# A change to a kernel

A Trainium2 kernel in raw Bass. Each change is traced through the code before it is run; then its result is given, and at the end why.

## The inputs

From the reference program:

~~~python
D_MODEL = 1024
BATCH = 1
SEQ = 256
DEPTH = 2
GRID_W = 64
CTX_LEN = 256
HEAD_DIM = 64
AXIS_DIM = HEAD_DIM // 2
ROPE_THETA = 10000.0
EPS = 1e-6
Q_BLOCK = 128
N_MOD = 6
GLA_HEADS = 4
GLA_DK = 64
GLA_DV = 128
GLA_GATE_RANK = 16
GLA_GATE_NORM = 16.0
GLA_CHUNK = 64
ATT_HEADS = 8
ATT_KV_HEADS = 2
SWA_HEADS = 16
SWA_KV_HEADS = 2
SWA_WINDOW = 128
MOE_GROUPS = 4
MOE_EXPERTS_PER_GROUP = 4
MOE_TOPK = 2
D_EXPERT = 256
EVEN_WIDTHS = (GLA_HEADS * GLA_DK, GLA_HEADS * GLA_DK, GLA_HEADS * GLA_DV, GLA_HEADS * GLA_DV,
               2 * GLA_GATE_RANK, ATT_HEADS * HEAD_DIM, ATT_KV_HEADS * HEAD_DIM, ATT_KV_HEADS * HEAD_DIM)
EVEN_IN = sum(EVEN_WIDTHS)
EVEN_MIX = GLA_HEADS * GLA_DV + ATT_HEADS * HEAD_DIM
ODD_Q = SWA_HEADS * HEAD_DIM
ODD_KV = SWA_KV_HEADS * HEAD_DIM
ODD_IN = ODD_Q + 2 * ODD_KV
ODD_MIX = ODD_Q
N_EVEN = (DEPTH + 1) // 2
N_ODD = DEPTH // 2
DEPTH_2 = 4
N_MIXERS = 4
RMS_EPS = 1e-6
NEG_INF = -1e30
TINY = 1e-30
A_HEADS = D_MODEL // HEAD_DIM
def setup_inputs(seed=0):
    out = dict(first_inputs(seed))
    for name, value in second_inputs(seed + 1).items():
        if name != "x":
            out[name + "_2"] = value
    return out
def setup_inputs(seed=0):
    import zlib
    import numpy as np
    out = dict(_drawn_inputs(seed))
    spreads = {}
    factors = {'norm_mix': 2.797,
     'gla_gate_b': 2.914,
     'gla_out_norm': 5.802,
     'att_q_norm': 8.0,
     'att_k_norm': 8.0,
     'swa_sink': 8.0,
     'swa_q_norm': 8.0,
     'swa_k_norm': 8.0,
     'router_group_b': 55.698,
     'router_expert_b': 18.489,
     'a_cmp_pos_k_2': 14.43,
     'b_sub_gain_2': 29.808,
     'norm_ffn': 3.551,
     'norm_post_2': 4.157}
    for name, (base, spread) in spreads.items():
        noise = np.random.default_rng([zlib.crc32(name.encode()), seed]).standard_normal(out[name].shape)
        drawn = base * np.exp(spread * noise) if base else spread * noise
        out[name] = jnp.asarray(drawn.astype(out[name].dtype))
    for name, factor in factors.items():
        out[name] = (out[name] * factor).astype(out[name].dtype)
    return out
~~~

## The kernel

This version passes the check below. Parts that the changes do not touch are left out, as marked.

~~~python
from contextlib import ExitStack
import numpy as np
import concourse.bass as bass
from concourse import mybir
F32 = mybir.dt.float32
F32R = mybir.dt.float32r
U32 = mybir.dt.uint32
ACT = mybir.ActivationFunctionType
ALU = mybir.AluOpType
AX = mybir.AxisListType
P = 128
S = 256
D = 1024
KT = D // P
LAT, CTX = 0, 1
NT = 2 * S // P
LT = S // P
HALF = 4 * 512
SLOTS = 3
# ... lines 20 to 23 left out
HD = 64
QSCALE = HD ** -0.5
# ... lines 26 to 40 left out
CMP_N, CMP_L, CMP_ST = (S - 32) // 16 + 1, 32, 16
LAMBDA_INIT = 0.8 - 0.6 * float(np.exp(-0.3))
IN_BLOCKS = {2: 7, 3: 8, 4: 7, 5: 8}
GATE_AT = {2: 2560, 3: 3072, 4: 2560, 5: 3072}
HEADS_AFTER = {2: 5, 3: 6, 4: 5, 5: 6}
Q_ROOTS = 2 * NT
# ... lines 47 to 71 left out
    at, out = 0, {}
# ... lines 73 to 76 left out
SMALL, N_SMALL = fields([
# ... lines 78 to 82 left out
CONST, N_CONST = fields([("ident", P), ("causal", LT * S), ("rope", LT * 64), ("pick", 2),
                         ("gla_masks", N_MASKS)])
LATE, N_LATE = fields([("band", LT * 512), ("cmp_bias", LT * 16 * CMP_N), ("cmp_valid", LT * CMP_N),
# ... lines 86 to 89 left out
STREAM, N_LOADS = fields(
# ... lines 91 to 94 left out
IN0_AT = [STREAM["in0"][0] + 2 * c for c in range(9)]
# ... lines 96 to 122 left out
    before = (p[:, None] < p[None, :]).astype(np.float32)
# ... lines 124 to 135 left out
def chunks_of(w):
    r = by_rows(w)
    out = []
    for n in range(0, w.shape[1], 512):
        if n + 512 <= w.shape[1]:
            out += [r[:, 0:4, n:n + 512], r[:, 4:8, n:n + 512]]
        else:
            out.append(r[:, :, n:n + 256])
    return out
# ... lines 145 to 154 left out
def host_layout(a):
    a = {k: np.asarray(v) for k, v in a.items()}
    ev, od, aw, cw = a["ev_w_in"][0], a["od_w_in"][0], a["a_w_in_2"][0], a["c_w_in_2"][0]
    mod = chunks_of(np.concatenate(list(a["mod_w"]), 1))
    w = mod[:2 * MOD_EARLY]
    in0 = chunks_of(np.concatenate([ev[:, 0:1536], ev[:, 1568:2336]], 1))
    for c in range(2 * MOD_BETWEEN):
        w += [in0[c], mod[2 * MOD_EARLY + c]]
    w += [in0[8]] + mod[2 * MOD_EARLY + 2 * MOD_BETWEEN:]
# ... lines 164 to 170 stand in the diff
    w += chunks_of(gates_first(2, np.concatenate([aw[:, 0:2560], aw[:, 2608:3632]], 1)))
    for name in ("a_cmp_w1_k_2", "a_cmp_w1_v_2"):
# ... lines 173 to 189 left out
    for at in range(0, P, 32):
# ... lines 191 to 207 left out
    for name, (lo, hi) in SMALL.items():
# ... lines 209 to 217 left out
        self.banks, self.full, self.free = banks, full, free
# ... lines 219 to 229 left out
    def filled_bank(self, eng):
        self.drains += 1
        eng.wait_ge(self.full, self.drains)
        return self.banks[(self.drains - 1) % len(self.banks)]
class Seen:
    def __init__(self, eng):
        self.eng, self.count = eng, {}
    def next(self, semaphore, n=1):
        self.count[semaphore.name] = self.count.get(semaphore.name, 0) + n
        self.eng.wait_ge(semaphore, self.count[semaphore.name])
# ... lines 240 to 242 left out
def build_program(nc, d_x, d_ctx, d_w, d_small, d_post, d_const, d_late, d_dilated, d_out, layers=6):
    with ExitStack() as stack:
        def sb(name, *shape):
            return stack.enter_context(nc.sbuf_tensor(name, [P, *shape], F32))
        def sem(name):
            return stack.enter_context(nc.semaphore(name))
# ... lines 249 to 252 left out
        bank = [stack.enter_context(nc.psum_tensor(f"bank{i}", [P, 512], F32)) for i in range(8)]
# ... lines 254 to 271 left out
        modT = sb("modT", 2 * 48, 2)
        modA = sb("modA", 2, 2, KT, 2)
        cond = sb("cond", KT, 2)
        hT4 = hT_flat[:, :].rearrange("p (k t) -> p k t", k=KT)
# ... lines 276 to 280 left out
        def split_views(name, T):
            return [v[:, 0:KT * T * P].rearrange("p (k t) -> p k t", k=KT) for v in split_at[name]]
        def sm(name, pattern=None, **sizes):
            lo, hi = SMALL[name]
            v = small[:, lo:hi]
            return v.rearrange(pattern, **sizes) if pattern else v
# ... lines 287 to 302 left out
        gate_rows = rows[:, :].rearrange("p (s n) -> p s n", s=2)
# ... lines 304 to 308 left out
        act_high = sem("act_high")
        act_low = sem("act_low")
        chunk_used = sem("chunk_used")
        a_full, a_free = sem("a_full"), sem("a_free")
# ... lines 313 to 320 left out
        mod_ready = sem("mod_ready")
# ... lines 322 to 327 stand in the diff
        half_neg_ready = sem("half_neg_ready")
        normed_ready = sem("normed_ready")
        x_ready = sem("x_ready")
        heads_ready = sem("heads_ready")
# ... lines 332 to 363 left out
        dve_step = sem("dve_step")
# ... lines 365 to 378 left out
        y_back = [[sem(f"y_back{h}{t}") for t in range(NT)] for h in range(2)]
        y_last = [sem(f"y_last{b}") for b in range(2)]
        A = Banks(bank[0:4], a_full, a_free)
        SC = Banks(bank[4:6], s_full, s_free)
        V = Banks(bank[6:8], v_full, v_free)
        PT = Banks(bank[0:2], pt_full, pt_free)
# ... lines 385 to 394 left out
        CARRY = Banks(bank[6:8], carry_full, carry_free)
        def pair_bank(eng, fill):
            eng.wait_ge(pairs_full, fill + 1)
            return bank[fill % 4]
# ... lines 399 to 404 stand in the diff
        zs = {0: Z[:, :].rearrange("p (t n) -> p t n", t=NT),
# ... lines 406 to 449 left out
        gathered = Z[:, 0:2 * NT * D].rearrange("p (t h n) -> p t h n", t=NT, h=2)
# ... lines 451 to 465 left out
        aq = ar(0, 2048)
# ... lines 467 to 483 left out
        tile_weight = stat[:, 756:756 + 2 * NT]
# ... lines 485 to 503 left out
        def tile_full(c, i=0):
# ... lines 505 to 508 left out
            n = STREAM[f"experts{i}"][0] + SLOTS * turn + k
# ... lines 510 to 517 stand in the diff
        @block.scalar
        def _(act):
            seen = Seen(act)
            def drain(*copies, func=ACT.Copy, pool=A):
                b = pool.filled_bank(act)
                for dst, src, scale, bias in copies:
                    f = func if bias is None else ACT.Identity
                    i = nc.scalar.activation(dst, src(b), f, scale=scale, bias=0.0 if bias is None else bias)
                i.then_inc(pool.free, 1)
            mod_copies = [0]
            def mod_copy(rows, n=1):
                for _ in range(min(n, MOD_STEPS - mod_copies[0])):
                    mod_copies[0] += 1
                    act.wait_ge(mod_full, mod_copies[0])
                    nc.scalar.activation(rows, mod_bank[:, :].rearrange("p (j n) -> p j n", j=4), ACT.Copy).then_inc(mod_copied, 1)
# ... lines 533 to 543 left out
            def chunk_high(n, full=None, halves=(0, 1)):
                slot = n % SLOTS
                act.wait_ge(slot_full[slot], 16 * (n // SLOTS + 1) if full is None else full)
                for h in halves:
                    half = slice(h * HALF // 2, (h + 1) * HALF // 2)
                    nc.scalar.activation(ring_high[:, slot, half], ring[:, slot, half], ACT.Copy).then_inc(high_ready, 1)
# ... lines 550 to 563 left out
            def sum_squares(src, t):
                nc.scalar.activation(scratch[:, :], src[:, t, :], ACT.Square, accum_out=ss[:, t:t + 1]).then_inc(sumsq_ready, 1)
                seen.next(sumsq_ready)
            def normed(t):
                seen.next(scale_ready)
                nc.scalar.activation(mix[:, t, :], x[:, t, :], ACT.Copy, scale=rstd[:, t:t + 1]).then_inc(normed_ready, 1)
# ... lines 570 to 589 left out
            def rows_features(t, gain=None):
                for h in range(2):
                    b = A.filled_bank(act)
                    split_drains.append(A.drains)
# ... lines 594 to 596 left out
                    else:
                        for k in range(4):
                            n = nc.scalar.activation(hT2[:, 4 * h + k, t * P:(t + 1) * P], b[:, k * P:(k + 1) * P], ACT.Copy,
                                                     scale=gain[:, 4 * h + k:4 * h + k + 1])
                    n.then_inc(a_free, 1)
            block_drains = [0]
            def block_out(dst, scale):
                t = block_drains[0] % LT
# ... lines 605 to 611 stand in the diff
                for n, (dst, T, w) in enumerate(blocks):
                    end = start + w // 256
                    if first is not None and first != STREAM["in0"][0] and w == 512 and start + SLOTS == made < n_chunks:
                        chunk_high(at(made))
                        made += 1
                    for t in range(T):
# ... lines 618 to 624 stand in the diff
                        chunk_high(at(made))
                        made += 1
                    if between:
                        between(n)
                    start = end
            def columns(dst, T, widths):
                at = [sum(widths[:n]) for n in range(len(widths))]
                return [(lambda t, c=c, w=w: dst[:, t, c:c + w], T, w) for c, w in zip(at, widths)]
            def q_features(dst, n_ft, T, scale):
                per = 4 // T
                for j in range(n_ft // per):
                    drain((dst[:, j * per * T * P:(j + 1) * per * T * P], lambda b: b[:, :], scale, None))
            def q_features_by(dst, n_ft, scale_of):
                for j in range(n_ft // 2):
                    drain(*[(dst[:, f * LT * P:(f + 1) * LT * P], lambda b, f=f: b[:, f % 2 * LT * P:(f % 2 + 1) * LT * P], scale_of(f), None)
# ... lines 640 to 666 left out
            def sparse_experts():
# ... lines 668 to 674 left out
                def y_out(j):
# ... lines 676 to 680 left out
                    nc.scalar.activation(tile_y[j % 3][:, 512:D], bank[5][:, :], ACT.Copy).then_inc(y_made, 1)
                x_high(0)
                for j in range(TILES + 1):
# ... lines 684 to 695 left out
                    if j:
# ... lines 697 to 702 stand in the diff
                        act.wait_ge(gx_full, 2 * j + h + 1)
                        if j:
                            act.wait_ge(gx_low, 2 * (j - 1) + h + 1)
                        for n in range(4):
                            k = 4 * h + n
                            m = nc.scalar.activation(group_raw[:, k * P:(k + 1) * P], bank[2 + h][:, n * P:(n + 1) * P], ACT.Identity,
                                                     scale=modA[:, 1, 1, k, 0:1], bias=modT[:, 48 + 24 + k, 0:1])
                        m.then_inc(gx_raw, 1)
                    for h in range(2):
                        half = slice(h * 512, (h + 1) * 512)
                        act.wait_ge(gx_raw, 2 * j + h + 1)
                        nc.scalar.activation(xT_high[j % 2][:, half], group_raw[:, half], ACT.Copy).then_inc(gx_high, 1)
                def hidden_high(u):
# ... lines 716 to 718 left out
                    nc.scalar.activation(hidT_high[u % 2], bank[6][:, 0:FE], ACT.Copy).then_inc(turn_high, 1)
# ... lines 720 to 754 left out
            def logits_out(T):
                drain((scratch[:, 0:T * P], lambda b: b[:, 0:T * P], 1.0, None))
            def route_exps(i):
                log_exp()
                for _ in range(2):
                    seen.next(route_in)
                    src = route_buf[_]
                    T = NT if i == 0 else LT
# ... lines 763 to 771 stand in the diff
                        seen.next(x_ready)
                    sum_squares(x, t)
                    if t > 0:
# ... lines 775 to 799 stand in the diff
                    attention_heads(0)
                else:
                    attention_heads(1)
                features(T, split="first")
                def after(n, t):
                    pool = lead_pool(n, T, t)
                    whole["y", i, n, t] = pool.free, pool.drains
# ... lines 807 to 902 left out
            def attention_heads(i):
                if i == 0:
                    q_features(aq, 4, NT, QSCALE)
                    for v in range(2):
                        drain((ak[:, v * 512:(v + 1) * 512], lambda b: b[:, :], 1.0, None))
                    for s in range(2):
                        keys = 512 if s == 0 else 256
                        n_u = LT * 8
                        for u in range(n_u + 2):
# ... lines 912 to 914 left out
                            if u < n_u:
                                seen.next(max_ready)
                                exp_probs(u, bank[2 + u % 4][:, 0:keys], p_ring[u % 3][:, 0:keys], s * 16 + u).then_inc(probs_ready, 1)
                            if u >= 2:
                                pT_pair_out(u - 2, keys)
# ... lines 920 to 928 stand in the diff
                            early_rows(LT, u)
                            early_rows(LT, u + 1)
                        if u < n_u:
                            seen.next(max_ready)
                            exp_probs(u, bank[2 + u % 4][:, :], p_ring[u % 3][:, 0:512], u, scale=head_rstd[:, root_of(u):root_of(u) + 1])
                            nc.scalar.activation(esink[:, u:u + 1], sm("sink")[:, u % 16:u % 16 + 1], ACT.Exp,
                                                 bias=nmax[:, u:u + 1]).then_inc(probs_ready, 1)
# ... lines 936 to 938 left out
            def second_layer(i):
# ... lines 940 to 948 left out
                def between(n):
# ... lines 950 to 1115 left out
        def _(pe):
# ... lines 1117 to 1138 left out
            def chunk_done_with(pool):
                tenancy[-1][1:] = [pool.full, pool.fills]
# ... lines 1141 to 1177 left out
            def transposes(src, T, first=0, last=KT):
                per = 4 // T
                for j in range(first // per, last // per):
                    b = A.take(pe)
                    for n in range(per):
                        for t in range(T):
                            i = nc.tensor.transpose(b[:, (n * T + t) * P:(n * T + t + 1) * P],
                                                    src[:, t, (j * per + n) * P:(j * per + n + 1) * P], ident)
                    i.then_inc(a_full, 1)
# ... lines 1187 to 1199 left out
            def first_block(name, second, early, constant, constant_second):
                hT = split_views(name, LT)
                low0 = seen.count.get("act_low", 0)
# ... lines 1203 to 1206 left out
                def products(w, c, t):
                    pe.wait_ge(act_low, low0 + 2 * t + c + 1)
# ... lines 1209 to 1223 left out
                products(w1, 1, 1).then_inc(block_full, 1)
# ... lines 1225 to 1235 stand in the diff
                        last = k0 + rows_per == KT
                        high, low = split_chunk(rows_per)
                        for t in range(tiles):
# ... lines 1239 to 1253 stand in the diff
                            after_chunk(n, k0 // rows_per)
                    if between:
                        between(n)
# ... lines 1257 to 1289 left out
            def head_features(src, n_ft, T):
                per = 4 // T
                for j in range(n_ft // per):
                    b = A.take(pe)
                    for n in range(per):
                        for t in range(T):
                            i = nc.tensor.transpose(b[:, (n * T + t) * P:(n * T + t + 1) * P], src(t, j * per + n), ident)
                    i.then_inc(a_full, 1)
# ... lines 1298 to 1421 left out
            def first_attention(i):
                if i == 0:
# ... lines 1424 to 1431 left out
                    for s in range(2):
                        keys = 512 if s == 0 else 256
                        k0 = 0 if s == 0 else S
                        def score(u):
                            banks = [SQ.take(pe) for _ in range(2)]
                            for n in range(2):
                                h, qt = (u + n) % 8, u // 8
                                nc.tensor.matmul(banks[n][:, 0:keys], q4[rows_of(h), h // 2, s * S + qt * P:s * S + (qt + 1) * P],
                                                 k4[rows_of(h), h // 4, k0:512], start=True, stop=True).then_inc(q_full, 1)
                        def weigh(u):
# ... lines 1442 to 1444 left out
                            for j in range(keys // P):
                                t = k0 // P + j
                                m = nc.tensor.matmul(out_bank[0][:, h * HD:(h + 1) * HD], pT_ring[u % 3][:, j * P:(j + 1) * P],
                                                     z[:, t, 2176 + (h // 4) * HD:2176 + (h // 4 + 1) * HD],
                                                     start=(j == 0), stop=(j == keys // P - 1))
                            if h == 7:
                                m.then_inc(v_full, 1)
                        attend(LT * 8, score, lambda u, b: turn_blocks(p_ring[u % 3], keys // P, b), weigh, probs_ready,
# ... lines 1453 to 1463 stand in the diff
                    def score(u):
# ... lines 1465 to 1479 left out
                    attend(LT * 16, score, lambda u, b: turn_blocks(p_ring[u % 3], 4, b), weigh, probs_ready,
                           between=lambda u: early_rows(1, LT, u), paired=True, turned=PT, filler=1, ahead=2)
# ... lines 1482 to 1666 left out
            def first_layer(i):
                T = NT if i == 0 else LT
                if i == 0:
# ... lines 1670 to 1677 stand in the diff
                    pe.wait_ge(small_loaded, 32)
                    project_narrow(NT, sm("lr_w", "p (k n) -> p k n", k=KT), 32)
                    A.drained(pe)
# ... lines 1681 to 1687 stand in the diff
                V.drained(pe)
                transposes(mix, T)
                project("first", T, [(T, 512)] * 2)
                CARRY.drained(pe)
# ... lines 1692 to 1961 left out
        def _(dve):
# ... lines 1963 to 1965 left out
            def signal(ins, semaphore):
                ins.then_inc(semaphore, 1)
                own[semaphore.name] = own.get(semaphore.name, 0) + 1
                return own[semaphore.name]
            def then(ins, semaphore=dve_step):
                dve.wait_ge(semaphore, signal(ins, semaphore))
# ... lines 1972 to 1977 left out
            def inv_root():
                seen.next(rstd_ready)
            splits = [0]
            def chunk_low(n, ready=None, halves=(0, 1)):
                slot = n % SLOTS
                if ready is None:
                    if 0 in halves:
                        splits[0] += 1
                    ready = 2 * splits[0]
                for h in halves:
                    half = slice(h * HALF // 2, (h + 1) * HALF // 2)
                    dve.wait_ge(high_ready, ready + (h - 1))
                    ve.tensor_tensor(ring_low[:, slot, half], ring[:, slot, half], ring_high[:, slot, half],
                                     ALU.subtract).then_inc(low_ready, 1)
# ... lines 1992 to 1998 left out
            features_split = [0]
            def features_low(name, T, between=None):
                per = 4 // T
                high, low = split_views(name, T)
                hT = hT4 if T == 4 else hT2
                for j in range(KT // per + 1):
                    if j < KT // per:
                        ks = slice(j * per, (j + 1) * per)
                        dve.wait_ge(a_free, split_drains[features_split[0]])
                        features_split[0] += 1
                        n = signal(ve.tensor_copy(high[:, ks, :], hT[:, ks, :]), act_high)
                    if j:
                        ks = slice((j - 1) * per, j * per)
                        dve.wait_ge(act_high, n - (j < KT // per))
# ... lines 2013 to 2018 stand in the diff
                    at = (slice(None), slice(4 * h, 4 * h + 4), slice(t * P, (t + 1) * P))
                    dve.wait_ge(a_free, split_drains[features_split[0]])
                    features_split[0] += 1
                    then(ve.tensor_copy(high[at], hT2[at]), act_high)
# ... lines 2023 to 2032 left out
            def head_squares(src, H, d, at, last=False):
                then(ve.tensor_tensor(scratch2[:, 0:H * d], src, src, ALU.mult))
                then(ve.tensor_reduce(head_ss[:, at:at + H], scratch2[:, 0:H * d].rearrange("p (h d) -> p h d", h=H), AX.X, ALU.add),
                     sums_ready if last else dve_step)
            def scale_heads(src, H, d, at):
                v = src.rearrange("p (h d) -> p h d", h=H)
                then(ve.tensor_tensor(v, v, over(head_rstd[:, at:at + H], d), ALU.mult))
            def gain_heads(src, H, gain):
                v = src.rearrange("p (h d) -> p h d", h=H)
                then(ve.tensor_tensor(v, v, under(gain, H), ALU.mult))
            def rotate(src, H, t, turned):
                v = src.rearrange("p (h a b f) -> p h a b f", h=H, a=2, b=2)
                c, s = (rope[:, t, n].unsqueeze(1).broadcast_to([P, H, 2, 16]) for n in range(2))
                x1, x2 = v[:, :, :, 0, :], v[:, :, :, 1, :]
                tmp = [turned[:, n, 0:H * 32].rearrange("p (h a f) -> p h a f", h=H, a=2) for n in range(4)]
                for n, (half, by) in enumerate(((x1, c), (x2, s), (x2, c), (x1, s))):
                    m = ve.tensor_tensor(tmp[n], half, by, ALU.mult)
                then(m)
                ve.tensor_tensor(x1, tmp[0], tmp[1], ALU.subtract)
                then(ve.tensor_tensor(x2, tmp[2], tmp[3], ALU.add))
            def twice(dst, src, H):
                return ve.tensor_copy(dst.rearrange("p (h two d) -> p h two d", h=H, two=2),
                                      src.rearrange("p (h d) -> p h d", h=H).unsqueeze(2).broadcast_to([P, H, 2, HD]))
# ... lines 2056 to 2071 left out
            def heads_second(first):
                z = zs[1]
                turned = Z[:, NT * 1280:NT * 1280 + 1024].rearrange("p (n m) -> p n m", n=4)
                gain = sm("swa_q", "p (a b f) -> p a b f", a=2, b=2)
                for t in range(LT):
# ... lines 2077 to 2100 stand in the diff
                            m = ve.tensor_tensor(tmp[n], src[:, :, :, b, :],
                                                 q_tables[:, t, n].unsqueeze(1).broadcast_to([P, 8, 2, 16]), ALU.mult)
                        then(m)
                        ve.tensor_tensor(dst[:, :, :, 0, :], tmp[0], tmp[1], ALU.subtract)
                        m = ve.tensor_tensor(dst[:, :, :, 1, :], tmp[2], tmp[3], ALU.add)
# ... lines 2106 to 2111 stand in the diff
                for d in range(2):
                    for f in range(2):
                        b = vbank()
                        at = slice((2 * d + f) * 512, (2 * d + f + 1) * 512)
                        bias = sm("gate_b")[:, 2 * d + f:2 * d + f + 1]
# ... lines 2117 to 2121 left out
                for d in range(2):
                    seen.next(gate_soft, 2)
                    for f in range(2):
                        for s in range(2):
                            lo = (2 * d + f) * 512 + s * S
# ... lines 2127 to 2242 left out
            def attention_second():
                dve.wait_ge(late_loaded, 16)
                then(ve.tensor_scalar(neg_sink, sm("sink"), -1.0, None, ALU.mult))
                def out(u):
# ... lines 2247 to 2250 left out
                    c = (at % 16) * HD
                    signal(ve.tensor_tensor(mix[:, at // 16, c:c + 512].rearrange("p (h d) -> p h d", h=8),
                                            b[:, :].rearrange("p (h d) -> p h d", h=8), over(rsum[:, 0:8], HD), ALU.mult), v_free)
# ... lines 2254 to 2260 stand in the diff
                        then(ve.tensor_tensor(b[:, away], b[:, away], band[:, u // 16, away], ALU.add))
                        then(ve.tensor_reduce(lam[:, 0:1], b[:, :], AX.X, ALU.max, negate=True))
# ... lines 2263 to 2268 left out
            def residual_mix(i, T):
                for n in range(2):
                    half = slice(n * 512, (n + 1) * 512)
                    for t in range(T):
                        dve.wait_ge(*whole["y", i, n, t])
# ... lines 2274 to 2426 left out
            def sparse_experts(T):
# ... lines 2428 to 2433 left out
                def hidden_low(j):
                    dve.wait_ge(ht_high, j + 1)
                    ve.tensor_tensor(hidT_low[j % 2], bank[6][:, 0:FE], hidT_high[j % 2], ALU.subtract).then_inc(ht_low, 1)
# ... lines 2437 to 2450 left out
                if layers > 1:
# ... lines 2452 to 2463 stand in the diff
                    for h in range(2):
                        half = slice(h * 512, (h + 1) * 512)
                        dve.wait_ge(gx_high, 2 * j + h + 1)
                        ve.tensor_tensor(xT_low[j % 2][:, half], group_raw[:, half], xT_high[j % 2][:, half],
                                         ALU.subtract).then_inc(gx_low, 1)
                def hidden_low(u):
                    dve.wait_ge(turn_high, u + 1)
                    ve.tensor_tensor(hidT_low[u % 2], bank[6][:, 0:FE], hidT_high[u % 2], ALU.subtract).then_inc(turn_low, 1)
                def group_sum_low(j):
                    for h in range(2):
                        half = slice(h * 512, (h + 1) * 512)
                        dve.wait_ge(sum_high, 2 * j + h + 1)
                        ve.tensor_tensor(group_low[:, half], bank[4 + h][:, :], group_high[:, half], ALU.subtract).then_inc(sum_low, 1)
                first = STREAM["experts1"][0]
# ... lines 2478 to 2504 left out
                dve.wait_ge(a_free, whole["gates2", 1])
                for q in range(2 * T):
# ... lines 2507 to 2512 left out
                    if q % 2:
                        signal(m, x_ready)
                dve.wait_ge(x_ready, own["x_ready"])
            def first_layer(i):
                T = NT if i == 0 else LT
# ... lines 2518 to 2526 stand in the diff
                    gla()
# ... lines 2528 to 2728 left out
                def normed(g):
                    inv_root()
                    for n in range(4):
                        at = slice(n * 2 * HD, (n + 1) * 2 * HD)
                        z = zs[3][:, g // 2, GATE_AT[3] + g % 2 * 512:GATE_AT[3] + g % 2 * 512 + 512]
                        m = ve.scalar_tensor_tensor(group(g)[:, at], group(g)[:, at], head_rstd[:, 4 * g + n:4 * g + n + 1], z[:, at],
                                                    ALU.mult, ALU.mult)
                    signal(m, mix_ready if g // 2 == LT - 1 else mix_first if g == 1 else dve_step)
# ... lines 2737 to 2830 left out
        def _(pool):
# ... lines 2832 to 2836 left out
            def inv_root(dst, src, n, width, done=rstd_ready):
                nc.gpsimd.tensor_scalar(src[:, 0:n], src[:, 0:n], 1.0 / width, EPS, ALU.mult, ALU.add).then_inc(mean_ready, 1)
                seen.next(mean_ready)
                nc.gpsimd.tensor_tensor(dst[:, 0:n], src[:, 0:n], half_neg[:, 0:n], ALU.pow).then_inc(done, 1)
# ... lines 2841 to 2880 left out
            def load_post(i, x_tiles):
                if x_tiles:
                    pool.wait_ge(x_ready, x_tiles)
# ... lines 2884 to 2891 left out
                nc.gpsimd.tensor_copy(earlier[:, :], late("before")).then_inc(earlier_ready, 1)
# ... lines 2893 to 2896 left out
            if layers > 2:
# ... lines 2898 to 2904 stand in the diff
            for i in range(2, layers):
# ... lines 2906 to 2912 left out
                for t in range(LT):
# ... lines 2914 to 2916 left out
                    nc.gpsimd.tensor_tensor(rstd[:, t:t + 1], ss[:, t:t + 1], half_neg[:, 0:1], ALU.pow).then_inc(rstd_ready, 1)
# ... lines 2918 to 3026 left out
def kernel(**inputs):
# ... lines 3028 to 3032 left out
    for name in ("x", "ctx", "weights", "small", "norm_post", "const", "late", "dilated"):
        arrays[name + "_dram"] = laid[name]
        aps.append(nc.dram_tensor(name + "_dram", laid[name].shape, F32, kind="ExternalInput").ap())
    aps.append(nc.dram_tensor("out_dram", (S, D), F32, kind="ExternalOutput").ap())
# ... lines 3037 to 3039 left out
~~~

## The check

Each version is built for the chip and then run in the instruction-level simulator with its race detector on. The run must end, and the outputs must be finite and agree with the reference within bounds. A version can fail by a data race, a semaphore race, a deadlock, NaN or inf, wrong values, a read of memory that it has not written, or a refusal by the build. The simulator fills memory that was never written with NaN and refuses most reads of bytes that still belong to an earlier tile. The race detector takes semaphore waits and drains, with what follows from them, as order. Queue order serves between TensorE's matmuls and transposes, except in the row-tile case below; on another engine it does not order a compute instruction's write after an earlier compute instruction's read, whatever the distance. It also counts as data races, when nothing orders them, two engines on one PSUM bank and 32-partition quadrant, reads included; two matmuls from different row tiles of one tiling mode into one bank and quadrant; and two Pool instructions in which different Q7 cores both read or both write the same 16 partitions, the cores being counted from each operand's start partition. A wait on an engine's compute instruction covers its earlier compute instructions. Most reads of SBUF or PSUM bytes last written under another tensor's name are refused, padding included.

## Change 1, to the kernel above

~~~diff
--- before.py
+++ after.py
@@ -164,7 +164,7 @@
     w += chunks_of(a["ev_w_out"][0])
     w += expert_chunks(a["exp_w_gate"][0], a["exp_w_up"][0], a["exp_w_down"][0],
                        [(kind, e) for e in range(NE) for kind in ("up", "down")])
-    w += chunks_of(od[:, 1024:1280]) + chunks_of(od[:, 0:1024])
+    w += chunks_of(od[:, 0:512]) + chunks_of(od[:, 1024:1280]) + chunks_of(od[:, 512:1024])
     w += chunks_of(a["od_w_out"][0])
     w += expert_chunks(a["exp_w_gate"][1], a["exp_w_up"][1], a["exp_w_down"][1],
                        [(kind, e) for e in range(NE) for kind in ("up", "down")])
@@ -322,6 +322,7 @@
         sumsq_ready = sem("sumsq_ready")
         sums_ready = sem("sums_ready")
         half_squares = sem("half_squares")
+        lower_weighed = sem("lower_weighed")
         mean_ready = sem("mean_ready")
         rstd_ready = sem("rstd_ready")
         scale_ready = sem("scale_ready")
@@ -399,6 +400,8 @@
         def level_fill(n, s, odd):
             return 4 + 4 * n + 2 * s + odd
         whole = {}
+        def stream_splits(n, t, k):
+            return (0 if t < LT else 4) + k // 2 + 1
         split_drains = []
         tenancy = []
         moe_at = {}
@@ -510,8 +513,8 @@
             return slot_full[n % SLOTS], 16 * (n // SLOTS + 1)
         def tail_part(q):
             return q // 2, slice(q % 2 * 512, (q % 2 + 1) * 512)
-        def lead_pool(n, T, t):
-            return CARRY if n == 0 and T == NT and t < 2 else A
+        def lead_pool(n, T, t, lead=False):
+            return CARRY if n == 0 and (T == NT or lead) and t < 2 else A
         def back_due(u):
             n = u - 5
             return n if 0 <= n < EPG * (G_TILES - 1) else None
@@ -605,7 +608,7 @@
                 block_drains[0] += 1
                 act.wait_ge(block_full, block_drains[0])
                 nc.scalar.activation(dst, bank[4 + t][:, :], ACT.Copy, scale=scale).then_inc(block_free, 1)
-            def projected(blocks, first=None, scale=lambda t: 1.0, after=None, between=None, by_tiles=False):
+            def projected(blocks, first=None, scale=lambda t: 1.0, after=None, between=None, by_tiles=False, lead=False):
                 n_chunks = sum(w // 256 for _, _, w in blocks)
                 at = (lambda c: first + c) if first != STREAM["in0"][0] else (lambda c: IN0_AT[c])
                 start, made = 0, SLOTS
@@ -618,7 +621,7 @@
                         if by_tiles and n == 0:
                             block_out(dst(t), scale(t))
                         else:
-                            drain((dst(t), lambda b, w=w: b[:, 0:w], scale(t), None), pool=lead_pool(n, T, t))
+                            drain((dst(t), lambda b, w=w: b[:, 0:w], scale(t), None), pool=lead_pool(n, T, t, lead))
                         if after:
                             after(n, t)
                     while first is not None and made < min(end + SLOTS, n_chunks):
@@ -697,6 +700,10 @@
                         y_out(j - 1)
                 if layers > 1:
                     chunk_high(STREAM["in1"][0])
+                for t in range(1, NT):
+                    act.wait_ge(y_back[1][t], 16)
+                    nc.scalar.activation(gathered[:, t, 1, :], gathered[:, t, 1, :], ACT.Copy,
+                                         scale=tile_weight[:, NT + t:NT + t + 1]).then_inc(lower_weighed, 1)
             def grouped_experts():
                 def rows_out(j):
                     for h in range(2):
@@ -763,9 +770,18 @@
                     nc.scalar.activation(src[:, 0:4 * T], src[:, 0:4 * T], ACT.Exp).then_inc(route_out, 1)
             def modulate(i, which, T, split=None, between=None):
                 features(T, lambda k, s: (modA[:, i, which, k, s:s + 1], modT[:, 48 * i + 24 * which + k, s:s + 1]), split, between)
+            def modulate_stream(i, s):
+                for j in range(KT // 2):
+                    b = A.filled_bank(act)
+                    split_drains.append(A.drains)
+                    for n in range(2):
+                        k = 2 * j + n
+                        m = nc.scalar.activation(hT4[:, k, s * S:(s + 1) * S], b[:, n * S:(n + 1) * S], ACT.Identity,
+                                                 scale=modA[:, i, 0, k, s:s + 1], bias=modT[:, 48 * i + k, s:s + 1])
+                    m.then_inc(a_free, 1)
             def first_layer(i):
                 T = NT if i == 0 else LT
-                for t in range(NT):
+                for t in range(LT if i else NT):
                     if i == 0:
                         act.wait_ge(x_loaded, 32)
                     else:
@@ -775,25 +791,37 @@
                         normed(t - 1)
                 if i == 0:
                     mod_copy(mod_rows_early, 1)
-                normed(NT - 1)
-                if i == 0:
+                    normed(NT - 1)
                     mod_copy(mod_rows_early, MOD_EARLY - 1)
                     seen.next(mod_ready)
-                modulate(i, 0, NT, "first", (lambda: chunk_high(STREAM["in0"][0])) if i == 0 else None)
-                for c in range(1, SLOTS):
-                    chunk_high(IN0_AT[c] if i == 0 else STREAM[f"in{i}"][0] + c)
+                    modulate(i, 0, NT, "first", lambda: chunk_high(STREAM["in0"][0]))
+                    for c in range(1, SLOTS):
+                        chunk_high(IN0_AT[c])
+                else:
+                    normed(1)
+                    modulate_stream(i, LAT)
+                    for c in range(1, SLOTS):
+                        chunk_high(STREAM["in1"][0] + c)
+                    for t in range(LT, NT):
+                        seen.next(x_ready)
+                        sum_squares(x, t)
+                        if t > LT:
+                            normed(t - 1)
+                    normed(NT - 1)
+                    modulate_stream(i, CTX)
                 if i == 0:
                     projected(columns(zs[0], NT, [512, 512, 512, 512, 256]), STREAM["in0"][0],
                               after=lambda n, t: mod_copy(mod_rows_late, int(t == NT - 1 and n < MOD_BETWEEN)))
                     drain((lrT, lambda b: b[:, :], 1.0, None))
                 else:
                     def after(n, t):
-                        if n == 0 and t == NT - 1:
+                        if n == 1 and t == NT - 1:
                             whole["k", i] = A.drains
-                        if n > 0:
-                            whole["q", i, n - 1, t] = A.drains
-                    projected([(lambda t: zs[1][:, t, 1024:1280], NT, 256)] + columns(zs[1], LT, [512, 512]), STREAM["in1"][0],
-                              after=after)
+                        if n != 1:
+                            pool = lead_pool(n, LT, t, True)
+                            whole["q", i, n // 2, t] = pool.free, pool.drains
+                    q_low, q_high = columns(zs[1], LT, [512, 512])
+                    projected([q_low, (lambda t: zs[1][:, t, 1024:1280], NT, 256), q_high], STREAM["in1"][0], after=after, lead=True)
                 whole["z", i] = A.drains
                 if i == 0:
                     gla()
@@ -920,9 +948,10 @@
                             if s == 1:
                                 out_high(0, u, n_u)
                 else:
+                    q_features(aq[:, 0:1024], 4, LT, QSCALE)
                     for v in range(2):
                         drain((ak[:, v * 512:(v + 1) * 512], lambda b: b[:, :], 1.0, None))
-                    q_features(aq, 8, LT, QSCALE)
+                    q_features(aq[:, 1024:2048], 4, LT, QSCALE)
                     n_u = LT * 16
                     for u in range(n_u + 2):
                         if u % 2 == 0:
@@ -1225,11 +1254,11 @@
                 block_fills[0] += LT
                 tenancy[-1][1:] = [block_full, block_fills[0]]
                 seen.count["act_low"] = low0 + 4
-            def project(name, T, blocks, between=None, after_chunk=None, begun=0):
+            def project(name, T, blocks, between=None, after_chunk=None, begun=0, lead=False, splits_of=None):
                 hT = split_views(name, T)
                 low0 = seen.count.get("act_low", 0)
                 for n, (tiles, w) in enumerate(blocks, begun):
-                    pools = [lead_pool(n, tiles, t) for t in range(tiles)]
+                    pools = [lead_pool(n, tiles, t, lead) for t in range(tiles)]
                     banks = []
                     rows_per = KT // (w // 256)
                     for k0 in range(0, KT, rows_per):
@@ -1239,15 +1268,15 @@
                             if k0 == 0:
                                 banks.append(pools[t].take(pe))
                             for k in range(rows_per):
-                                ready = low0 + (k0 + k) * T // 4 + 1
-                                if n == 0 and t == 0 and ready > seen.count.get("act_low", 0):
+                                ready = low0 + (splits_of(n, t, k0 + k) if splits_of else (k0 + k) * T // 4 + 1)
+                                if (splits_of or n == 0 and t == 0) and ready > seen.count.get("act_low", 0):
                                     seen.next(act_low)
                                 i = split_product(banks[t][:, 0:w], [v[:, k0 + k, t * P:(t + 1) * P] for v in hT],
                                                   (high[:, k, :], low[:, k, :]), k0 + k == 0, k0 + k == KT - 1)
                             if last:
                                 i.then_inc(pools[t].full, 1)
                         if last:
-                            chunk_done_with(A)
+                            chunk_done_with(pools[-1])
                         else:
                             chunk_done(i)
                         if after_chunk:
@@ -1453,11 +1482,12 @@
                                between=(lambda u: early_rows(0, NT, u)) if s == 0 else None, paired=True, turned=PT, filler=1, ahead=2)
                 else:
                     z = zs[1]
-                    seen.next(heads_ready)
-                    head_features(lambda t, f: mix[:, t, f * P:(f + 1) * P], 2, NT)
                     for half in range(2):
                         seen.next(heads_ready)
                         head_features(lambda t, f: q_turned[:, t, (4 * half + f) * P:(4 * half + f + 1) * P], 4, LT)
+                        if half == 0:
+                            seen.next(heads_ready)
+                            head_features(lambda t, f: mix[:, t, f * P:(f + 1) * P], 2, NT)
                     A.drained(pe)
                     q8 = aq.rearrange("p (f t) -> p f t", f=8)
                     k4 = ak[:, 0:1024].rearrange("p (v t) -> p v t", v=2)
@@ -1670,8 +1700,8 @@
                     mod_early()
                     transposes(mix, NT, 4)
                 else:
-                    seen.next(normed_ready, NT)
-                    transposes(mix, NT)
+                    seen.next(normed_ready, LT)
+                    transposes(mix[:, 0:LT], LT)
                 if i == 0:
                     project("first", NT, [(NT, 512)] * 4 + [(NT, 256)],
                             after_chunk=lambda n, kh: mod_half(mod_rows_late, kh) if n < MOD_BETWEEN else None)
@@ -1681,7 +1711,11 @@
                     CARRY.drained(pe)
                     gla()
                 else:
-                    project("first", NT, [(NT, 256)] + [(LT, 512)] * 2)
+                    def context_rows(n, kh):
+                        if n == 0 and kh == 0:
+                            seen.next(normed_ready, LT)
+                            transposes(mix[:, LT:NT], LT)
+                    project("first", NT, [(LT, 512), (NT, 256), (LT, 512)], after_chunk=context_rows, lead=True, splits_of=stream_splits)
                     A.drained(pe)
                     CARRY.drained(pe)
                 first_attention(i)
@@ -2013,6 +2047,19 @@
                         signal(ve.tensor_tensor(low[:, ks, :], hT[:, ks, :], high[:, ks, :], ALU.subtract), act_low)
                     if j == 0 and between:
                         between()
+            def stream_low(s):
+                high, low = split_views("first", NT)
+                at = slice(s * S, (s + 1) * S)
+                for j in range(KT // 2 + 1):
+                    if j < KT // 2:
+                        ks = slice(2 * j, 2 * j + 2)
+                        dve.wait_ge(a_free, split_drains[features_split[0]])
+                        features_split[0] += 1
+                        n = signal(ve.tensor_copy(high[:, ks, at], hT4[:, ks, at]), act_high)
+                    if j:
+                        ks = slice(2 * j - 2, 2 * j)
+                        dve.wait_ge(act_high, n - (j < KT // 2))
+                        signal(ve.tensor_tensor(low[:, ks, at], hT4[:, ks, at], high[:, ks, at], ALU.subtract), act_low)
             def rows_low(t, name="project"):
                 high, low = split_views(name, LT)
                 for h in range(2):
@@ -2077,24 +2124,24 @@
                     for n, (half, by) in enumerate(((0, 0), (1, 1), (1, 0), (0, 1))):
                         m = ve.tensor_tensor(q_tables[:, t, n], rope[:, t, by], gain[:, :, half, :], ALU.mult)
                 then(m)
-                dve.wait_ge(a_free, whole["k", 1])
-                for t in range(NT):
-                    head_squares(z[:, t, 1024:1152], 2, HD, 2 * t, t == NT - 1)
-                chunk_low(first + SLOTS)
-                inv_root()
-                for t in range(NT):
-                    k = z[:, t, 1024:1152]
-                    scale_heads(k, 2, HD, 2 * t)
-                    gain_heads(k, 2, sm("swa_k"))
-                    if t < LT:
-                        rotate(k, 2, t, turned)
-                    n = twice(mix[:, t, 0:256], k, 2)
-                signal(n, heads_ready)
-                chunk_low(first + SLOTS + 1)
+                def keys():
+                    dve.wait_ge(a_free, whole["k", 1])
+                    for t in range(NT):
+                        head_squares(z[:, t, 1024:1152], 2, HD, 2 * t, t == NT - 1)
+                    chunk_low(first + SLOTS + 1)
+                    seen.next(rstd_ready, 2)
+                    for t in range(NT):
+                        k = z[:, t, 1024:1152]
+                        scale_heads(k, 2, HD, 2 * t)
+                        gain_heads(k, 2, sm("swa_k"))
+                        if t < LT:
+                            rotate(k, 2, t, turned)
+                        n = twice(mix[:, t, 0:256], k, 2)
+                    signal(n, heads_ready)
                 for half in range(2):
                     at = slice(512 * half, 512 * (half + 1))
                     for t in range(LT):
-                        dve.wait_ge(a_free, whole["q", 1, half, t])
+                        dve.wait_ge(*whole["q", 1, half, t])
                         src, dst = (v[:, t, at].rearrange("p (h a b f) -> p h a b f", h=8, a=2, b=2) for v in (z, q_turned))
                         tmp = [turned[:, n, :].rearrange("p (h a f) -> p h a f", h=8, a=2) for n in range(4)]
                         for n, b in enumerate((0, 1, 1, 0)):
@@ -2106,6 +2153,9 @@
                         dve.wait_ge(heads_ready if t == LT - 1 else dve_step, signal(m, heads_ready if t == LT - 1 else dve_step))
                     for t in range(LT):
                         head_squares(z[:, t, at], 8, HD, Q_ROOTS + 16 * half + 8 * t, t == LT - 1)
+                    if half == 0:
+                        chunk_low(first + SLOTS)
+                        keys()
             def gla():
                 dve.wait_ge(small_loaded, 32)
                 then(ve.memset(rows[:, 1024:2048], 0.0))
@@ -2254,7 +2304,7 @@
                 n_u = LT * 16
                 for u in range(n_u + 5):
                     if u < n_u:
-                        if u in (0, 8):
+                        if u == 8:
                             inv_root()
                         root, away = root_of(u), slice((1 - u // 16) * P, (2 - u // 16) * P)
                         b = SQ.filled_bank(dve)
@@ -2452,12 +2502,17 @@
                     chunk_low(STREAM["in1"][0])
                 dve.wait_ge(a_free, whole["gates2", 0])
                 for h in (1, 0):
-                    for t in range(T):
-                        y = gathered[:, t, h, :]
-                        dve.wait_ge(y_back[h][t], 16)
-                        then(ve.scalar_tensor_tensor(y, y, tile_weight[:, h * T + t:h * T + t + 1], gate_rows[:, t // LT, :],
-                                                     ALU.mult, ALU.mult))
-                        signal(ve.tensor_tensor(x[:, t, :], x[:, t, :], y, ALU.add), dve_step if h else x_ready)
+                    y = gathered[:, 0, h, :]
+                    dve.wait_ge(y_back[h][0], 16)
+                    then(ve.scalar_tensor_tensor(y, y, tile_weight[:, h * T:h * T + 1], gate_rows[:, 0, :], ALU.mult, ALU.mult))
+                    signal(ve.tensor_tensor(x[:, 0, :], x[:, 0, :], y, ALU.add), dve_step if h else x_ready)
+                for t in range(1, T):
+                    y = gathered[:, t, 0, :]
+                    dve.wait_ge(lower_weighed, t)
+                    dve.wait_ge(y_back[0][t], 16)
+                    then(ve.scalar_tensor_tensor(y, y, tile_weight[:, t:t + 1], gathered[:, t, 1, :], ALU.mult, ALU.add))
+                    then(ve.tensor_tensor(y, y, gate_rows[:, t // LT, :], ALU.mult))
+                    signal(ve.tensor_tensor(x[:, t, :], x[:, t, :], y, ALU.add), x_ready)
                 dve.wait_ge(x_ready, own["x_ready"])
             def grouped_experts(T):
                 def rows_split(j):
@@ -2518,9 +2573,15 @@
                 if i == 0:
                     modulation(0, 4 * MOD_EARLY, [(0, 0)])
                 first = STREAM[f"in{i}"][0]
-                features_low("first", NT, (lambda: chunk_low(first)) if i == 0 else None)
-                for c in range(1, SLOTS):
-                    chunk_low(IN0_AT[c] if i == 0 else first + c)
+                if i == 0:
+                    features_low("first", NT, lambda: chunk_low(first))
+                    for c in range(1, SLOTS):
+                        chunk_low(IN0_AT[c])
+                else:
+                    stream_low(LAT)
+                    for c in range(1, SLOTS):
+                        chunk_low(first + c)
+                    stream_low(CTX)
                 if i == 0:
                     for c in range(SLOTS, 9):
                         chunk_low(IN0_AT[c])
@@ -2898,7 +2959,7 @@
                 load_post(2, 0)
             if layers > 1:
                 of_tiles(NT)
-                for lo, hi in ((0, Q_ROOTS), (Q_ROOTS, Q_ROOTS + 16), (Q_ROOTS + 16, Q_ROOTS + 32)):
+                for lo, hi in ((Q_ROOTS, Q_ROOTS + 16), (0, Q_ROOTS), (Q_ROOTS + 16, Q_ROOTS + 32)):
                     of_heads(lo, hi, HD)
                 of_tiles(LT)
                 add_back()
~~~

### Trace

1. Hunks in order.
- `host_layout`: in1 weights become q 0:512, k/v 1024:1280, q 512:1024.
- One semaphore is added, `lower_weighed`, and one helper, `stream_splits`.
- `lead_pool` gains `lead` (CARRY = banks 6 and 7), as do `projected` and `project`.
- ACT `sparse_experts` scales `gathered[:, t, 1, :]` in place for t = 1..3.
- ACT `first_layer(1)` works by stream, through `modulate_stream`.
- `after` records pool and count, and the `aq`/`ak` drains are reordered.
- PE: `splits_of`, `chunk_done_with(pools[-1])`, split transposes, new heads order.
- DVE: `stream_low`, `keys()` after q half 0, `inv_root` only at u == 8, fused weighting.
- Pool: `of_heads` order is changed.

2. Weight order. `chunks_of` gives 2 + 1 + 2 = 5 chunks. ACT lists `[q_low, k/v, q_high]` with widths 512, 256, 512. PE lists `(LT, 512), (NT, 256), (LT, 512)`, so `rows_per` is 4, 8, 4. Chunks 0,1 / 2 / 3,4 match the layout and the `dst` columns.

3. Lower weighting. ACT waits `y_back[1][t]` at 16, then increments `lower_weighed` once for each of t = 1, 2, 3. DVE waits `lower_weighed >= t`, so tile t is done when it is read. The weight column `NT + t` equals the old `h * T + t` at h = 1, T = 4. DVE forms y0·w0 + y1·w1, then multiplies by the gate: the same sum as before. Each in-place step on `y` sits in `then`. Tile 0 adds into x twice, and the second path's `then` waits on `dve_step` past the first add. `x_ready` still rises once per tile, in tile order.

4. Is `tile_weight` complete when ACT reads it? Its writer is left out. The gathers follow expert output, and that output needs DVE's `hidden_low`, which comes after routing on DVE. If the weights come from routing, they are ordered; no printed line contradicts this.

5. Is Z overwritten while DVE still reads `gathered`? ACT's first drain into `zs[1]` comes after both loops, which have taken `x_ready` to its last layer-0 increment; the last read of `gathered` is before that. ACT does write hT4's latent half earlier, after two `x_ready`. By then the expert stage of DVE is complete, since an `x_ready` increment covers DVE's earlier instructions. hT's other uses are not printed.

6. Norm pass. ACT: ss0, ss1, `normed(0)`, `normed(1)`, then ss2, ss3, `normed(2)`, `normed(3)`. Each needs one `scale_ready`. The old loop asked for `normed(t-1)` before tile t+1, and `normed(1)` now comes before ss2. `of_tiles` is left out; the printed Pool loop over LT tiles computes `rstd[:, t:t + 1]` tile by tile. The old final `normed(NT - 1)` also needed no later tile, so no lookahead is implied.

7. Transposes. PE waits two `normed_ready`. `transposes(mix[:, 0:LT], LT)` has per = 2, so there are four A fills, each holding k pair × two tiles. ACT reads `b[:, n * S:(n + 1) * S]`, 256 columns for feature k = 2j+n, into `hT4[:, k, s*S...]`. This fits. The context gives four more. `split_drains` gets 8 entries and `stream_low` consumes 4 + 4.

8. `act_low` waits. Block 0, t=0: k 0,2 need 1,2 and chunk 1 needs 3,4. t=1 adds none. Block 1: t=0,1 need at most 4; t=2, k 0,2,4,6 need 5..8. Each rise is exactly one, so a single `seen.next` suffices. Block 2 adds none, and the count ends at low0+8.

9. Does the context work inside chunk 0 deadlock?
- PE finishes chunk 0's products using latent splits 1 and 2.
- It then waits `normed_ready` 4, which ACT gives after `modulate_stream(LAT)` and `chunk_high` 1 and 2. Those need only DMAs and PE's latent transposes.
- The A takes for context wait for latent drains, already issued on ACT.
- DVE does low 1, low 2, then `stream_low(CTX)`.

There is no cycle.

10. Banks 6 and 7. Block 0 takes CARRY twice, as the old (NT,256) block did, so the parity is kept. Earlier readers on DVE and ACT precede `normed_ready`: `x_ready` covers DVE's reads and `normed`'s own increment covers ACT's. ACT's `lead_pool(n, T, t, lead)` agrees with PE's. The tenancy of chunk 1 uses `pools[-1]` = CARRY with its fills, and T = NT blocks still end in A.

11. Ring. On ACT, block 0 has start 0, made 3, n_chunks 5: `chunk_high(3)` comes before the drains, and its slot load needs chunk 0 done, which PE signals before the context transposes. After block 0, `chunk_high(4)` needs chunk 1 done. DVE does low 3 after q half 0 and low 4 after the k squares, the same order as the highs. Block 1 needs only chunk 2, so `whole["k", 1]` is reachable before low 4. Block 2 then gets both.

12. DVE heads. Half 0 waits on `carry_free` from the tuple; half 1 on `a_free`. Could half 0 write `q_turned` or `turned` before DVE's earlier instructions have finished reading? `then(m)` after the `q_tables` lines waits on a later DVE instruction and covers them. `turned` is reused by `rotate` after the wait on half 0's `heads_ready`. In `keys`, `twice` writes `mix` after `whole["k", 1]`, hence after PE's context transposes.

13. Roots. `sums_ready` now arrives as q0, k, q1, and Pool takes (8..24), (0..8), (24..40). `seen.next(rstd_ready, 2)` takes both q0 and k before `scale_heads`. The third wait is at u == 8, where heads 8..15 first need half 1. At u = 0 the roots are already covered.

14. Head features. PE takes heads_ready 1 (q half 0, two banks), 2 (k, two banks), 3 (q half 1, two banks). ACT drains `aq[:, 0:1024]`, `ak`, `aq[:, 1024:2048]` in that order. PE transposes follow the whole `project`, so the `aq` writes come after the products have read the splits.

15. Legality. `ACT.Copy` with a [P,1] scale is the form `normed` already uses. The `scalar_tensor_tensor` is SBUF only with all starts at partition 0. One semaphore is added; the total cannot be formed from the printed lines.

16. Weighing. No certain fault appears. The riskiest new access is the context half, made later than block 0's first products. It is closed by `ready > seen.count` with `stream_splits` 5..8, and by `seen.next(x_ready)` before the drains into Z. What remains uncertain is the unprinted writer of `tile_weight`, the aliases of hT and the semaphore total. The forecast is a pass.

Verdict before the run: it passes the check (chance of passing: 83 in 100).

### Result

The version passed the check. It also gave the right result on a Trainium2 chip.

## Why change 1 passed

A near version failed with a data race:

~~~text
RaceCondition: Single-core race (core 0)
WRITE(ring_float32) without proper synchronization with prior op READ(ring_float32r) which is PE instruction #2884, but this WRITE is only synchronized with PE instructions through #2870. The current op is SDMA packets on HWDGE queue of SP (qSPDynamicHW) engines 0,1,2,3,4,5,6,7,8,9,10,11,12,13,14,15 (#166 on engine 0).
Prior Instruction I-6551 :  PE Matmult out=[dt.float32@bank7_set:[[512, 128], [1, 512]]] in=[dt.float32r@ring_float32r_set+4096:[[6144, 128], [1, 512]], dt.float32r@arena_float32r_set+2176:[[8200, 128], [1, 128]]] start_tensor_calc=False stop_tensor_calc=False tile_size=(128, 128) tile_position=(0, 0) 
[cut]
~~~

From that version to this one:

~~~diff
--- before.py
+++ after.py
@@ -1277,5 +1277,5 @@
                                 i.then_inc(pools[t].full, 1)
                         if last:
-                            chunk_done_with(A)
+                            chunk_done_with(pools[-1])
                         else:
                             chunk_done(i)
~~~

The easiest place to break was the release of ring chunk 1, the second chunk of the first block. With `lead=True` and `(LT, 512)`, `lead_pool` gives CARRY (banks 6 and 7) for both tiles, so this block's products make no fill in A. The line that holds is `chunk_done_with(pools[-1])`: it stores `[pool.full, pool.fills]` of CARRY, a count reached only by `i.then_inc(pools[t].full, 1)` after tile 1's last product.

The near version stored A's count. The newest A fills then were the transposes that `context_rows` issues after chunk 0, before chunk 1's products. Waiting for that count does not cover those products, so the slot can be refilled while PE still reads it. The message fits: SDMA packets of the SP queue write `ring_float32` against PE read #2884, a Matmult into `bank7_set`, with order only through #2870. That this matmult is tile 1's product on chunk 1 is likely; the message does not name the chunk. The race rule comes from the checker and the message.

Before the change, the first block was `(NT, 256)`: its tiles 2 and 3 went to A, so `chunk_done_with(A)` named the block's last fill.

The trace in hindsight. Step 10 decided it: "The tenancy of chunk 1 uses `pools[-1]` = CARRY with its fills". It gives the right fact without saying what A's count would have missed, and step 16 names another access, the late context half, as the riskiest. Step 11 relies on the same release when chunk 4 takes chunk 1's slot. Step 4 (the writer of `tile_weight`), the other uses of hT in step 5, `of_tiles` in step 6 and the semaphore total in step 15 rested on left-out lines. The pass settles these for the simulator and the build; the separate chip run gave the right result.

To carry over. When a block's products move to another PSUM pool, check that the release of its last weight chunk names the semaphore and fill count of the pool the last tile fills, especially where other fills of the old pool are issued in between.
